# A change to a kernel

A Trainium2 kernel in Tile. Each change is traced through the code before it is run; then its result is given, and at the end why.

## The inputs

From the reference program:

~~~python
D_MODEL = 1024
BATCH = 1
SEQ = 512
DEPTH = 2
GRID_W = 64
CTX_LEN = 256
HEAD_DIM = 128
N_HEADS = D_MODEL // HEAD_DIM
N_KV_HEADS = N_HEADS // 4
Q_GROUP = N_HEADS // N_KV_HEADS
Q_BLOCK = 128
ATTN_SCALE = HEAD_DIM ** -0.5
ROPE_THETA = 10000.0
ROPE_PAIRS = HEAD_DIM // 4
CONV_WIDTH = 31
CONV_CH = D_MODEL
POOL_WINDOWS = (2, 4, 8, 16)
POOL_GROUPS = len(POOL_WINDOWS)
POOL_CH = D_MODEL
POOL_GROUP_CH = POOL_CH // POOL_GROUPS
N_BRANCH = 3
D_FF = 2816
FFN_CONV_WIDTH = 3
N_MOD = 6
ATTN_W = N_HEADS * HEAD_DIM
KV_W = N_KV_HEADS * HEAD_DIM
Q_END = ATTN_W
K_END = Q_END + KV_W
V_END = K_END + KV_W
CONV_END = V_END + 2 * CONV_CH
POOL_END = CONV_END + POOL_CH
D_IN = POOL_END + N_BRANCH * D_MODEL
DEEPNORM_ALPHA = (2 * DEPTH) ** 0.25
DEEPNORM_BETA = (8 * DEPTH) ** -0.25
LN_EPS = 1e-5
RMS_EPS = 1e-6
PLE_DIM = 256
EPS = 1e-6
MLA_HEADS = 4
MLA_Q_RANK = 384
MLA_KV_RANK = 256
MLA_NOPE = 128
MLA_ROPE = 64
MLA_V = 128
MLA_WIDTH = MLA_HEADS * MLA_V
GLA_HEADS = 4
def setup_inputs(seed=0):
    out = dict(first_inputs(seed))
    for name, value in second_inputs(seed + 1).items():
        if name != "x":
            out[name + "_2"] = value
    return out
def setup_inputs(seed=0):
    import zlib
    import numpy as np
    out = dict(_drawn_inputs(seed))
    spreads = {}
    factors = {'ctx': 8.0,
     'c_ctx': 5.424,
     'b_ada': 4.355,
     'b_in': 8.0,
     'q_gain': 8.0,
     'k_gain': 8.0,
     'conv_dw_b': 8.0,
     'conv_ln_g': 8.0,
     'conv_ln_b': 8.0,
     'conv_pw_b': 8.0,
     'pool_scale': 6.181,
     'b_out': 7.228,
     'ffn_dw_b': 8.0,
     'ln_mix_2': 2.744,
     'mla_q_norm_2': 8.0,
     'mla_kv_norm_2': 8.0,
     'gla_b_gate_fwd_2': 3.775,
     'gla_b_gate_bwd_2': 3.639,
     'gla_out_norm_2': 5.497,
     'ple_norm_2': 200.0,
     'final_norm_2': 21.588}
    for name, (base, spread) in spreads.items():
        noise = np.random.default_rng([zlib.crc32(name.encode()), seed]).standard_normal(out[name].shape)
        drawn = base * np.exp(spread * noise) if base else spread * noise
        out[name] = jnp.asarray(drawn.astype(out[name].dtype))
    for name, factor in factors.items():
        out[name] = (out[name] * factor).astype(out[name].dtype)
    return out
~~~

## The kernel

This version passes the check below. Parts that the changes do not touch are left out, as marked.

~~~python
import itertools
from contextlib import ExitStack
import numpy as np
import concourse.bass as bass
import concourse.tile as tile
from concourse import mybir
from concourse.masks import make_identity
F32 = mybir.dt.float32
F32R = mybir.dt.float32r
I32 = mybir.dt.int32
U32 = mybir.dt.uint32
AF = mybir.ActivationFunctionType
ALU = mybir.AluOpType
AX = mybir.AxisListType
PSUM = bass.MemoryType.PSUM
DRAM = bass.MemoryType.DRAM
P = 128
D = 1024
KT = 8
SEQ = 512
CTX = 256
NTOK = SEQ + CTX
DEPTH = 2
FT = 22
FCHS = (4, 4, 4, 4, 6)
LN_EPS = 1e-5
RMS_EPS = 1e-6
ALPHA = (2 * DEPTH) ** 0.25
WINDOWS = (2, 4, 8, 16)
ATTN_SCALE = 128 ** -0.5
COLS1 = [("b_ada", 48), ("b_a", 8), ("b_g", 8), ("b_pool", 8), ("b_gate", 24), ("b_v", 2),
         ("dw_b", 8), ("cln_g", 8), ("cln_b", 8), ("pw_b", 8), ("pool_scale", 8), ("b_out", 8),
         ("ln1_g", 8), ("ln1_b", 8), ("ln2_g", 8), ("ln2_b", 8), ("fdw_b", 22),
# ... lines 34 to 47 left out
CH_KV, CH_Q, CH_AG, CH_POOL, CH_GATE = 0, 2, 6, 14, 18
class W:
    def __init__(self, pieces, kp, mc):
        self.pieces, self.kp, self.mc = pieces, kp, mc
    def part(self, i, k, c0, c1):
        t = self.pieces[k // self.kp][i]
        o = (k % self.kp) * self.mc
        return t[:, o + c0:o + c1]
    def hi(self, k, c0, c1):
        return self.part(0, k, c0, c1)
    def lo(self, k, c0, c1):
        return self.part(1, k, c0, c1)
class Net:
    NA, NB, NT, NU, NW = 25, 13, 12, 0, 5
    NC1, NT1, NW1, NU1, NP1, NB1 = 27, 11, 4, 5, 3, 30
    NC2, NCG, NCM, NG2 = 20, 13, 25, 7
    NWR, NWH = 3, 4
    wprio, cprio = 300, -1500
    wshare_attn, wshare_rest, wshare = 0, 0, 0
    nfirst = (1, 3)
    nrings = (dict(T=12, N="T", Q="T", W=5, U="W", E="X", P="A", KV="A", H="A"),
              dict(T=11, N="T", Q="T", W=4, U=5, E="X", P=3, KV=4, H="A"))
    steps = ("cckkkkggqqqthhhccqqiqiccippppppgtghhhcicqqqiicckkkkpppptppgghhccqqhqcciiippppppggthhchciiipppppp",
             "kkkkqqccggthhccqqiiccppppppggthhccqqiikkkkccppppppggthhccqqiiccppppppggthhcciipppppp")
    steps2 = "00" + "g0g1g" + "01g0" + "0100" + "cccc" + "1rlrm" + "g1g1g1g1" + "v1"
    bprio, sprio = 300, 500
    wshare_mla = 0
    def __init__(self, es, tc, a):
        self.es, self.tc, self.nc, self.a = es, tc, tc.nc, a
        nc = self.nc
        self.n_w, self.npt, self.nps = 0, 0, 0
        self.cst = es.enter_context(tc.tile_pool(name="cst", bufs=1))
        self.wp = es.enter_context(tc.tile_pool(name="wp", bufs=1))
        self.xp = es.enter_context(tc.tile_pool(name="xp", bufs=1))
        self.dr = es.enter_context(tc.tile_pool(name="dr", bufs=1, space=DRAM))
        self.uid = 0
        self.cols2 = []
        for l in range(DEPTH):
            t = self.cst.tile([P, NCOL2], F32, name=f"cols2{l}")
            nc.sync.dma_start(t, a["cols2"][l])
            self.cols2.append(t)
        self.fin = self.cst.tile([P, 8], F32, name="fin")
        nc.sync.dma_start(self.fin, a["final_norm"])
        c = self.cst
        self.ident = c.tile([P, P], F32, name="ident")
        make_identity(nc, self.ident)
        self.ones = c.tile([P, P], F32, name="ones")
        nc.vector.memset(self.ones, 1.0)
        self.nhalf = c.tile([P, 16], F32, name="nhalf")
        nc.vector.memset(self.nhalf, -0.5)
        self.cmean = c.tile([P, P], F32, name="cmean")
        nc.vector.memset(self.cmean, 1.0 / 32)
    def nm(self, s):
        self.uid += 1
        return f"{s}{self.uid}"
    def al(self, role, dt=F32):
        pool, tag, bufs, w = self.roles[role]
        return pool.tile([P, w], dt, tag=tag, bufs=bufs, name=self.nm(tag))
    def A(self, dt=F32):
        return self.al("A", dt)
    def B(self, dt=F32):
        return self.al("B", dt)
    def T(self, dt=F32):
        return self.al("T", dt)[:, :SEQ]
    def U(self, dt=F32):
        return self.al("U", dt)
    def G(self, dt=F32):
        return self.al("G", dt)
    def X(self, dt=F32):
        return self.al("X", dt)
    def S(self, n=16, dt=F32, tag="small"):
        return self.cst.tile([P, 16], dt, tag=tag, bufs=24, name=self.nm("s"))[:, :n]
    def ps(self, tag="pp"):
        while isinstance(self.pstags[tag], str):
            tag = self.pstags[tag]
        pool, bufs, w = self.pstags[tag]
        return pool.tile([P, w], F32, tag=tag, bufs=bufs, name=self.nm(tag))
    def ps2(self, *tags):
        self.nps += 1
        return self.ps(tags[self.nps % len(tags)])
    def rings(self, l, p):
        width = dict(N=512, Q=512, T=512, W=(816, 512)[l], U=(816, 544)[l], E=NTOK, P=NTOK, KV=NTOK, H=(NTOK, 512)[l])
        for r, n in self.nrings[l].items():
            self.roles[r] = self.roles[n] if isinstance(n, str) else (p, r, n, width[r])
    def wload(self, src, kt, mc):
        nc = self.nc
        self.pump()
        kp = min(kt, 1024 // mc)
        pieces = []
        for k0 in range(0, kt, kp):
            n = min(kp, kt - k0) * mc
            raw = self.wp.tile([P, 1024], F32, tag="wr", bufs=self.NWR, name=self.nm("wr"))
            hi = self.wp.tile([P, 1024], F32R, tag="wh", bufs=self.NWH, name=self.nm("wh"))
            lo = self.wp.tile([P, 1024], F32R, tag="wl", bufs=self.NWH, name=self.nm("wl"))
            with self.tc.high_priority(offset=self.wprio):
                nc.sync.dma_start(raw[:, :n].rearrange("p (k m) -> p k m", m=mc), src[:, k0:k0 + n // mc, :])
                nc.scalar.copy(hi[:, :n], raw[:, :n])
                self.n_w += 1
# ... lines 146 to 149 left out
    def mm(self, out, l, r, start, stop):
        return self.nc.tensor.matmul(out, l, r, start=start, stop=stop)
    def proj(self, ps, w, m0, m1, xs, segs, ks=None, start=True, stop=True):
        ks = list(range(len(xs))) if ks is None else ks
        for i, k in enumerate(ks):
            xh, xl = xs[k] if isinstance(xs, list) else xs[k]
            first, last = start and i == 0, stop and i == len(ks) - 1
            wh, wl = w.hi(i, m0, m1), w.lo(i, m0, m1)
            for c0, n in segs:
                self.mm(ps[:m1 - m0, c0:c0 + n], wh, xh[:, c0:c0 + n], first, False)
            for c0, n in segs:
                self.mm(ps[:m1 - m0, c0:c0 + n], wh, xl[:, c0:c0 + n], False, False)
            for c0, n in segs:
                self.mm(ps[:m1 - m0, c0:c0 + n], wl, xh[:, c0:c0 + n], False, last)
    def rsqrt(self, x, n, out=None, scale=1.0):
        y = self.S(n) if out is None else out
        self.nc.gpsimd.tensor_tensor(y, x, self.nhalf[:, :n], ALU.pow)
        if scale != 1.0:
            self.nc.gpsimd.tensor_scalar(y, y, scale, None, op0=ALU.mult)
        return y
    def rms_scale(self, ss, n, d, scale=1.0):
        x = self.S(n)
        self.nc.gpsimd.tensor_scalar(x, ss[:, :n], 1.0 / d, RMS_EPS, op0=ALU.mult, op1=ALU.add)
        return self.rsqrt(x, n, None, scale)
    def bcast_cols(self, ps, r, nt):
        for t in range(nt):
            self.mm(ps[:, t * P:(t + 1) * P], r[:, t:t + 1].broadcast_to([P, P]), self.ident, True, True)
    def in_order(self, ins):
        for a, b in zip(ins, ins[1:]):
            self.tc.add_manual_dep(b.ins, a.ins.name, mybir.DependencyInfo(mybir.DependencyClass.NoSync, mybir.DependencyReason.DATA),
                                   reason="in_order")
    def colsum(self, ps, tiles, n, square=None):
# ... lines 182 to 195 left out
    def ln_center(self, ys, n, tmp):
        nc = self.nc
        s1 = self.ps("st")
        self.colsum(s1, ys, n)
        cp = tmp()
        nc.scalar.activation(cp[:, :n], s1[:, :n], AF.Copy, scale=1.0 / D)
        mb = self.ps("st")
        for c in range(0, n, 512):
            w = min(512, n - c)
            self.mm(mb[:, c:c + w], self.cmean, cp[:, c:c + w], True, True)
        for y in ys:
            nc.vector.tensor_tensor(y, y, mb[:, :n], ALU.subtract)
# ... lines 208 to 214 left out
        pv = self.ps("st")
# ... lines 216 to 220 left out
    def ln(self, ys, n, tmp):
        self.ln_center(ys, n, tmp)
        return self.inv_rms(ys, n, D, LN_EPS, tmp)
    def ln_tile(self, r, n, tag="st"):
        rb = self.ps(tag)
        self.bcast_cols(rb, r, n // P)
        return rb[:, :n]
    def ln_split(self, hi, lo, y, rb, g, b, e):
        nc = self.nc
        nc.vector.scalar_tensor_tensor(e, y, g, rb, ALU.mult, ALU.mult)
        nc.scalar.activation(hi, e, AF.Identity, bias=b)
        nc.vector.scalar_tensor_tensor(lo, e, b, hi.bitcast(F32), ALU.add, ALU.subtract)
    def split(self, hi, lo, t):
        self.nc.scalar.copy(hi, t)
        self.nc.vector.tensor_tensor(lo, t, hi.bitcast(F32), ALU.subtract)
    def pump(self, all=False):
        while self.bg or self.loaded:
            if self.loaded:
                self.ada_step(*self.loaded)
                self.loaded = None
            if self.bg:
                l, p, k, st = self.bg.pop(0)
                raw = self.c1.tile([P, 2048], F32, tag="wa", bufs=1, name=self.nm("wa"))
                self.nc.sync.dma_start(raw, self.a["w_ada"][l, k * P:(k + 1) * P, p[0] * 512:p[0] * 512 + 2048])
                self.loaded = (l, p, k, st, raw)
            if not all:
                return
    def ada_queue(self, l, passes):
        for p in passes:
            st = {}
            self.bg += [(l, p, k, st) for k in range(KT)]
    def ada_step(self, l, chunks, k, st, raw):
        nc = self.nc
        nj = len(chunks)
        if k == 0:
            if l not in self.mods:
                self.mods[l] = self.c1.tile([P, 48, 2], F32, name=f"mods{l}")
            st["acc"] = self.c1.tile([P, 512], F32, tag="adac", bufs=1, name=self.nm("adac"))
        ps, cp = self.ps("ada"), st["acc"]
# ... lines 260 to 269 left out
        pt = self.ps("ada")
        for q in range(4):
            nc.tensor.transpose(pt[:, q * P:q * P + r.stop], cp[r, q * P:(q + 1) * P], self.ident[r, r])
        for j, ch in enumerate(chunks):
            src = pt[:, :512].rearrange("p (q x) -> p q x", q=4)[:, :, 32 * j:32 * j + 2]
            f = slice(4 * ch, 4 * ch + 4)
            nc.vector.tensor_tensor(mods[:, f, :], src, bada[:, f].unsqueeze(2).broadcast_to([P, 4, 2]), ALU.add)
    def col(self, l, name):
        o, w = OFF1[name]
        return self.cols[l][:, o:o + w]
    def mod(self, l, m):
        return self.mods[l][:, m * 8:(m + 1) * 8, :]
    def affine_mod(self, l, ms, mt, g=None, b=None):
        v = self.nc.vector
        G = self.c1.tile([P, 8, 2], F32, tag="aff", bufs=8, name=self.nm("G"))
# ... lines 285 to 287 left out
        Bt = self.c1.tile([P, 8, 2], F32, tag="aff", bufs=8, name=self.nm("Bt"))
# ... lines 289 to 294 left out
    def table(self, l, i):
        nc = self.nc
        g = self.c1.tile([P, P], F32, tag=f"grow{i}", bufs=1, name=self.nm("grow"))
        nc.sync.dma_start(g, self.a["gains"][l:l + 1, i * P:(i + 1) * P].broadcast_to([P, P]))
        gb = g.unsqueeze(1).broadcast_to([P, 4, P])
        out = []
        for src in ("rope_cos", "rope_sin"):
            t = self.al("N")[:, :SEQ]
            nc.sync.dma_start(t, self.a[src])
            tv = t.rearrange("p (t d) -> p t d", t=4)
            nc.gpsimd.tensor_tensor(tv, tv, gb, ALU.mult)
            out.append(t)
        return out[0], out[1], g
    def norm_rope(self, ps, pvw, brow, nh, tp, tab, ss):
        nc = self.nc
        n = 2 * nh * P
# ... lines 311 to 331 left out
    def tok_proj(self, ps, w, xs, c0, m0=0):
        for j in range(2):
            c = c0 + j * P
            o = ps[:, j * 256:(j + 1) * 256]
            for k in range(len(xs)):
                xh, xl = xs[k]
                self.mm(o, xh[:, c:c + P], w.hi(k, m0, m0 + 256), k == 0, False)
                self.mm(o, xh[:, c:c + P], w.lo(k, m0, m0 + 256), False, False)
                self.mm(o, xl[:, c:c + P], w.hi(k, m0, m0 + 256), False, k == len(xs) - 1)
    def kv(self, l, j, toks, out):
        nc = self.nc
        tab = self.table(l, 1)
        w = self.wload(self.a["w_in"][l, CH_KV + j], KT, 256)
        brow = self.c1.tile([P, 256], F32, tag="brow", bufs=2, name=self.nm("brow"))
        nc.sync.dma_start(brow[:, :P], self.a["b_rows"][l:l + 1, 1024 + j * P:1024 + (j + 1) * P].broadcast_to([P, P]))
        vh, vl = self.al("KV", F32R), self.al("KV", F32R)
        kh, kl = self.al("KV", F32R), self.al("KV", F32R)
        ss = self.S(6)
        os = []
        for tp in range(3):
            ps = self.ps("pp")
            self.tok_proj(ps, w, *toks[tp])
            pv = ps[:, :512].rearrange("p (t h d) -> p t h d", t=2, h=2)
            vv = pv[:, :, 1, :]
            dst = slice(2 * tp * P, (2 * tp + 2) * P)
            hv = vh[:, dst].rearrange("p (t d) -> p t d", t=2)
            nc.scalar.copy(hv, vv)
            nc.vector.tensor_tensor(vl[:, dst].rearrange("p (t d) -> p t d", t=2), vv, hv.bitcast(F32), ALU.subtract)
            os.append(self.norm_rope(ps, pv[:, :, 0:1, :], brow[:, :P], 1, tp, tab, ss[:, 2 * tp:2 * tp + 2]))
            yield
        r = self.rms_scale(ss, 6, 128)
        for tp in range(3):
            o = os[tp]
            for i in range(2):
                nc.scalar.activation(o[:, i * P:(i + 1) * P], o[:, i * P:(i + 1) * P], AF.Copy, scale=r[:, 2 * tp + i:2 * tp + i + 1])
            pt = self.ps("pt")
            for i in range(2):
                nc.tensor.transpose(pt[:, i * P:(i + 1) * P], o[:, i * P:(i + 1) * P], self.ident)
            self.split(kh[:, tp * 256:tp * 256 + 256], kl[:, tp * 256:tp * 256 + 256], pt[:, :256])
        out["kv", j] = kh, kl, vh, vl
        yield
    def qproj(self, l, hp, toks, tab, ntp, out):
        nc = self.nc
        w = self.wload(self.a["w_in"][l, CH_Q + hp], KT, 256)
        brow = self.c1.tile([P, 256], F32, tag="brow", bufs=2, name=self.nm("brow"))
        nc.sync.dma_start(brow, self.a["b_rows"][l:l + 1, hp * 256:(hp + 1) * 256].broadcast_to([P, 256]))
        ss = self.S(12)
        os = []
        for tp in range(ntp):
            ps = self.ps("pp")
            self.tok_proj(ps, w, *toks[tp])
            pv = ps[:, :512].rearrange("p (t h d) -> p t h d", t=2, h=2)
            os.append(self.norm_rope(ps, pv, brow, 2, tp, tab, ss[:, 4 * tp:4 * tp + 4]))
            if tp == ntp - 1:
                out["qn", hp] = os, ss
            yield
    def qtrans(self, os, ss):
        nc = self.nc
        qs = []
        for o in os:
            pt = self.ps("pt")
            for t in range(2):
                for h in range(2):
                    nc.tensor.transpose(pt[:, h * 256 + t * P:h * 256 + (t + 1) * P],
                                        o[:, (t * 2 + h) * P:(t * 2 + h + 1) * P], self.ident)
            qh, ql = self.al("Q", F32R)[:, :SEQ], self.al("Q", F32R)[:, :SEQ]
            self.split(qh, ql, pt[:, :512])
            qs.append((qh, ql))
        n = 4 * len(os)
        return qs, self.rms_scale(ss, n, 128, ATTN_SCALE)
    def softmax(self, ps, n, sc, out):
        nc = self.nc
        nm = self.S(1, tag="sx")
        nc.vector.tensor_reduce(nm, ps[:, :n], AX.X, ALU.max, negate=True)
        nb = self.S(1, tag="sx")
        nc.vector.tensor_tensor(nb, nm, sc, ALU.mult)
        sm = self.S(1, tag="sx")
        nc.scalar.activation(out, ps[:, :n], AF.Exp, bias=nb, scale=sc, accum_out=sm)
        rs = self.S(1, tag="sx")
        nc.vector.reciprocal(rs, sm)
        nc.scalar.activation(out, out, AF.Copy, scale=rs)
    def head(self, l, h, ntp, out):
        nc = self.nc
        kh, kl, vh, vl = out["kv", h // 4]
        qs, sc = out["q", h // 2]
        th = out["gate", h // 2][h % 2]
        hd = h % 2
        m = self.X()
        bv = self.col(l, "b_v")[:, h // 4:h // 4 + 1]
        for tp in range(ntp):
            qh, ql = qs[tp]
            k0, nk = (0, NTOK) if tp < 2 else (SEQ, CTX)
            pr = []
            for j in range(2):
                c = hd * 256 + j * P
                ps = self.ps("ps")
                segs = [(0, 512, 0), (512, 256, 512)] if tp < 2 else [(512, 256, 0)]
                for lq, rk, st, sp in ((qh, kh, True, False), (qh, kl, False, False), (ql, kh, False, True)):
                    for kc, n, oc in segs:
                        self.mm(ps[:, oc:oc + n], lq[:, c:c + P], rk[:, kc:kc + n], st, sp)
                p = self.al("P")
                self.softmax(ps, nk, sc[:, 4 * tp + 2 * j + hd:4 * tp + 2 * j + hd + 1], p[:, :nk])
                pr.append(p)
            po = self.ps("pv")
            nkt = nk // P
            for kk in range(0, nkt, 2):
                pt = self.ps("pt")
                for i in range(2):
                    for j in range(2):
                        nc.tensor.transpose(pt[:, i * 256 + j * P:i * 256 + (j + 1) * P],
                                            pr[j][:, (kk + i) * P:(kk + i + 1) * P], self.ident)
                ph, pl = self.T(F32R), self.T(F32R)
                self.split(ph, pl, pt[:, :512])
                for i in range(2):
                    kt = kk + i + k0 // P
                    first, last = kk + i == 0, kk + i == nkt - 1
                    vs = slice(kt * P, (kt + 1) * P)
                    ss = slice(i * 256, (i + 1) * 256)
                    self.mm(po[:, :256], vh[:, vs], ph[:, ss], first, False)
                    self.mm(po[:, :256], vh[:, vs], pl[:, ss], False, False)
                    self.mm(po[:, :256], vl[:, vs], ph[:, ss], False, last)
            c = slice(tp * 256, (tp + 1) * 256)
            nc.scalar.activation(m[:, c], po[:, :256], AF.Identity, bias=bv)
            nc.vector.scalar_tensor_tensor(m[:, c], th[:, c], 1.0, m[:, c], ALU.add, ALU.mult)
            if tp == ntp - 1:
                out["m", h] = m
            yield
    def gate(self, *args):
        out = []
        for _ in self.gate_steps(*args, out):
            pass
        return out
    def gate_steps(self, l, i, pr, hs, segs, n, role, out):
        nc = self.nc
        w = self.wload(self.a["w_in"][l, CH_GATE + 4 * i + pr], KT, 256)
        for t in range(2):
            ps = self.ps("pp")
            self.proj(ps, w, t * P, (t + 1) * P, hs, segs)
            th = self.al(role)
            c = i * 8 + 2 * pr + t
            nc.scalar.activation(th[:, :n], ps[:, :n], AF.Tanh, bias=self.hb[:, c:c + 1], scale=0.5)
            out.append(th)
            yield
    def conv_in(self, l, t, hs, segs, yd):
# ... lines 476 to 483 left out
        for o, (c0, sn) in zip(offs, segs):
            nc.scalar.activation(gl[:, o:o + sn], pa[:, c0:c0 + sn], AF.Identity, bias=self.col(l, "b_a")[:, t:t + 1])
        yield
        pg = self.ps("pp")
        self.proj(pg, w, P, 2 * P, hs, segs)
        th = self.al("E")
        nc.scalar.activation(th[:, :n], pg[:, :n], AF.Tanh, bias=self.hbg[:, t:t + 1], scale=0.5)
        for o, (c0, sn) in zip(offs, segs):
            g = gl[:, o:o + sn]
            nc.vector.scalar_tensor_tensor(g, th[:, c0:c0 + sn], 1.0, g, ALU.add, ALU.mult)
        with tc.high_priority(offset=self.cprio):
            no = tot - 30
            y = self.al("W")[:, :no]
            ws = self.cw[:, t * 31:(t + 1) * 31]
            nc.vector.tensor_scalar(y, gl[:, 0:no], ws[:, 0:1], self.col(l, "dw_b")[:, t:t + 1], op0=ALU.mult, op1=ALU.add)
            for i in range(1, 31):
                nc.vector.scalar_tensor_tensor(y, gl[:, i:i + no], ws[:, i:i + 1], y, ALU.mult, ALU.add)
# ... lines 501 to 503 left out
    def padded(self, segs, pad):
        offs, o = [], pad
        for _, sn in segs:
            offs.append(o)
            o += sn + pad
        return offs, o
    def zero_pads(self, t, segs, offs, tot):
        a = 0
        for o, (_, sn) in zip(offs, segs):
            self.nc.gpsimd.memset(t[:, a:o], 0.0)
            a = o + sn
        self.nc.gpsimd.memset(t[:, a:tot], 0.0)
    def pool_branch(self, l, g, hs, segs, out, md):
        nc = self.nc
        w = self.wload(self.a["w_in"][l, CH_POOL + g], KT, 256)
        win = WINDOWS[g]
        n = sum(s[1] for s in segs)
        xs = []
        for i in range(2):
            c = 2 * g + i
            ps = self.ps("pp")
            self.proj(ps, w, i * P, (i + 1) * P, hs, segs)
            ph, pl = self.al("H", F32R), self.al("H", F32R)
            offs, tot = self.padded(segs, 8)
            u, f, oth = self.U(), self.U(), None
            self.zero_pads(u, segs, offs, tot)
            for o, (c0, sn) in zip(offs, segs):
                nc.scalar.activation(u[:, o:o + sn], ps[:, c0:c0 + sn], AF.Identity, bias=self.col(l, "b_pool")[:, c:c + 1])
            ext = win // 2 - 1
            a0, a1 = 8 - ext, tot - 8 + ext
            nc.gpsimd.tensor_tensor(f[:, a0:a1], u[:, a0 - 1:a1 - 1], u[:, a0:a1], ALU.add)
            cur, wd = f, 2
            while wd < win:
                h = wd // 2
                a0, a1 = a0 + h, a1 - h
                if oth is None:
                    oth = self.U()
                nc.gpsimd.tensor_tensor(oth[:, a0:a1], cur[:, a0 - h:a1 - h], cur[:, a0 + h:a1 + h], ALU.add)
                cur, oth = oth, cur
                wd *= 2
            hw = win // 2
            for o, (_, sn) in zip(offs, segs):
                nc.gpsimd.tensor_tensor(cur[:, o:o + hw], cur[:, o:o + hw], self.edge[:, g * 16:g * 16 + hw], ALU.mult)
                if hw > 1:
                    nc.gpsimd.tensor_tensor(cur[:, o + sn - hw + 1:o + sn], cur[:, o + sn - hw + 1:o + sn],
                                            self.edge[:, g * 16 + 8:g * 16 + 8 + hw - 1], ALU.mult)
            p = cur[:, 8:tot - 8]
            nc.vector.scalar_tensor_tensor(p, p, 1.0 / win, u[:, 8:tot - 8], ALU.mult, ALU.subtract)
            for o, (c0, sn) in zip(offs, segs):
                self.split(ph[:, c0:c0 + sn], pl[:, c0:c0 + sn], cur[:, o:o + sn])
            xs.append((ph, pl))
            yield
        ths = []
        yield from self.gate_steps(l, 2, g, hs, segs, n, "E", ths)
        w = self.wload(self.a["pool_w"][l, g], 2, 256)
        for i in range(2):
            c = 2 * g + i
            ps = self.ps("pp")
            self.proj(ps, w, i * P, (i + 1) * P, xs, segs)
            th = ths[i]
            sc = self.col(l, "pool_scale")[:, c:c + 1]
            nc.scalar.activation(th[:, :n], th[:, :n], AF.Identity, scale=sc, bias=sc)
            nc.vector.tensor_tensor(th[:, :n], ps[:, :n], th[:, :n], ALU.mult)
            m = out["m", c]
            nc.gpsimd.tensor_tensor(m[:, :n], m[:, :n], th[:, :n], ALU.add)
            nc.sync.dma_start(md[c][:, :n], m[:, :n])
            yield
    def mixer(self, l, xsrc, hs, toks, region):
        nc, tc = self.nc, self.tc
        last = l == DEPTH - 1
        segs = [(0, SEQ)] if last else [(0, SEQ), (SEQ, CTX)]
        ntp = 2 if last else 3
        n = SEQ if last else NTOK
        self.hb = self.c1.tile([P, 24], F32, tag="hb", bufs=1, name=self.nm("hb"))
        nc.vector.tensor_scalar(self.hb, self.col(l, "b_gate"), 0.5, None, op0=ALU.mult)
        self.hbg = self.c1.tile([P, 8], F32, tag="hbg", bufs=1, name=self.nm("hbg"))
        nc.vector.tensor_scalar(self.hbg, self.col(l, "b_g"), 0.5, None, op0=ALU.mult)
        self.cw = self.c1.tile([P, 248], F32, tag="cw", bufs=1, name=self.nm("cw"))
        nc.vector.tensor_scalar(self.cw, self.col(l, "dw_w"), 0.5, None, op0=ALU.mult)
        md = [self.dr.tile([P, NTOK], F32, name=self.nm("md")) for _ in range(KT)]
        yd = [self.dr.tile([P, NTOK], F32, name=self.nm("yd")) for _ in range(KT)]
        self.wshare = self.wshare_attn
        tab = self.table(l, 0)
        o = {}
        def transposed():
            for hp in range(4):
                o["q", hp] = self.qtrans(*o["qn", hp])
                yield
        def gates0():
            for hp in range(4):
                o["gate", hp] = []
                yield from self.gate_steps(l, 0, hp, hs, segs, n, "X", o["gate", hp])
        chain = itertools.chain.from_iterable
        streams = {
            "k": chain(self.kv(l, j, toks, o) for j in range(2)),
            "q": chain(self.qproj(l, hp, toks, tab, ntp, o) for hp in range(4)),
            "t": transposed(),
            "g": gates0(),
            "h": chain(self.head(l, h, ntp, o) for h in range(0, 8, 2)),
            "i": chain(self.head(l, h, ntp, o) for h in range(1, 8, 2)),
            "c": chain(self.conv_in(l, t, hs, segs, yd) for t in range(KT)),
            "p": chain(self.pool_branch(l, g, hs, segs, o, md) for g in range(4)),
        }
        for step in self.steps[l].replace(" ", ""):
            next(streams[step])
        region(2)
        self.wshare = self.wshare_rest
        ys = []
        for t in range(KT):
            y = self.B()
            nc.sync.dma_start(y[:, :n], yd[t][:, :n])
            ys.append(y)
        yv = [y[:, :n] for y in ys]
        rb = self.ln_tile(self.ln(yv, n, self.B), n)
        gates = [self.gate(l, 1, pr, hs, segs, n, "GT") for pr in range(4)]
        ms = []
        for t in range(KT):
            m = self.X()
            nc.sync.dma_start(m[:, :n], md[t][:, :n])
            ms.append(m)
        vs = []
        for t in range(KT):
            y = ys[t]
            nc.vector.scalar_tensor_tensor(y[:, :n], y[:, :n], self.col(l, "cln_g")[:, t:t + 1], rb, ALU.mult, ALU.mult)
            nc.scalar.activation(y[:, :n], y[:, :n], AF.Identity, bias=self.col(l, "cln_b")[:, t:t + 1])
            th = self.B()
            nc.scalar.activation(th[:, :n], y[:, :n], AF.Tanh, scale=0.5)
            nc.vector.scalar_tensor_tensor(th[:, :n], th[:, :n], 1.0, y[:, :n], ALU.add, ALU.mult)
            vh, vl = self.al("AB"[t // 4], F32R), self.al("AB"[t // 4], F32R)
            self.split(vh[:, :n], vl[:, :n], th[:, :n])
            vs.append((vh, vl))
        mh = []
        for pr in range(4):
            ths = gates[pr]
            w = self.wload(self.a["conv_pw"][l, pr], KT, 256)
            for i in range(2):
                c = 2 * pr + i
                ps = self.ps("pp")
                self.proj(ps, w, i * P, (i + 1) * P, vs, segs)
                o = self.B()
                nc.scalar.activation(o[:, :n], ps[:, :n], AF.Identity, bias=self.col(l, "pw_b")[:, c:c + 1], scale=0.5)
                nc.vector.scalar_tensor_tensor(o[:, :n], ths[i][:, :n], 1.0, o[:, :n], ALU.add, ALU.mult)
                (nc.vector if c == KT - 1 else nc.gpsimd).tensor_tensor(ms[c][:, :n], ms[c][:, :n], o[:, :n], ALU.add)
            if pr >= 2:
                for t in (r_(0, 6) if pr == 2 else r_(6, 8)):
                    a, b = self.A(F32R), self.A(F32R)
                    for c0, sn in segs:
                        self.split(a[:, c0:c0 + sn], b[:, c0:c0 + sn], ms[t][:, c0:c0 + sn])
                    mh.append((a, b))
        return mh
    def out_ffn(self, l, xsrc, mh, norm=None):
        nc, tc = self.nc, self.tc
        last = l == DEPTH - 1
        segs = [(0, SEQ)] if last else [(0, SEQ), (SEQ, CTX)]
        bsegs = [(0, 256), (256, 256)] if last else segs
        n = SEQ if last else NTOK
        def gsel(c0):
            return 1 if c0 >= SEQ else 0
        g2 = self.c1.tile([P, 8, 2], F32, tag="aff", bufs=8, name=self.nm("g2"))
        nc.vector.tensor_scalar(g2, self.mod(l, 2), 0.5, None, op0=ALU.mult)
        gb = self.c1.tile([P, 8, 2], F32, tag="aff", bufs=8, name=self.nm("gb"))
        nc.vector.tensor_tensor(gb, self.mod(l, 2), self.col(l, "b_out").unsqueeze(2).broadcast_to([P, 8, 2]), ALU.mult)
        xs = []
        if norm is not None:
# ... lines 668 to 670 left out
            an = self.c1.tile([P, 8], F32, name=self.nm("an"))
            nc.vector.tensor_scalar(an, g, ALPHA, None, op0=ALU.mult)
            nc.vector.scalar_tensor_tensor(gb, b.unsqueeze(2).broadcast_to([P, 8, 2]), ALPHA, gb, ALU.mult, ALU.add)
        for t in range(KT):
# ... lines 675 to 678 left out
            for s, (c0, sn) in enumerate(segs):
                nc.scalar.activation(x[:, c0:c0 + sn], x[:, c0:c0 + sn], AF.Identity, bias=gb[:, t, s:s + 1],
                                     scale=1.0 if norm is not None else ALPHA)
            xs.append(x)
        G2, B2 = self.affine_mod(l, 4, 3, self.col(l, "ln1_g"), self.col(l, "ln1_b"))
        ag = self.c1.tile([P, 2, 8], F32, tag="ag", bufs=1, name=self.nm("ag"))
        nc.vector.tensor_scalar(ag[:, 0, :], self.col(l, "ln1_g"), ALPHA, None, op0=ALU.mult)
        nc.vector.tensor_scalar(ag[:, 1, :], self.col(l, "ln1_b"), ALPHA, None, op0=ALU.mult)
        h2 = [(None, None)] * KT
        resid = []
# ... lines 689 to 709 left out
        g5 = self.c1.tile([P, 8, 2], F32, tag="aff", bufs=8, name=self.nm("g5"))
# ... lines 711 to 741 left out
    def ffn_first(self, l, h2, bsegs, segs, n):
        nf = self.nfirst[l]
        pss = []
        for s, sg in enumerate(bsegs):
            for f in range(nf):
                w = self.wload(self.a["w_up"][l, f], KT, 256)
                for i in range(2):
                    if s == 0:
                        pss.append(self.ps("pp"))
                    self.proj(pss[2 * f + i], w, i * P, (i + 1) * P, h2, [sg])
        return [self.ffn_act(l, f, pss[2 * f], pss[2 * f + 1], segs, n) for f in range(nf)]
    def ffn_up(self, l, f, h2, segs, n):
        w = self.wload(self.a["w_up"][l, f], KT, 256)
        pa, pu = self.ps("pp"), self.ps("pp")
        self.proj(pa, w, 0, P, h2, segs)
        self.proj(pu, w, P, 2 * P, h2, segs)
        return self.ffn_act(l, f, pa, pu, segs, n)
    def ffn_act(self, l, f, pa, pu, segs, n):
        nc = self.nc
        cw = self.col(l, "fdw_w")[:, 3 * f:3 * f + 3]
# ... lines 762 to 767 left out
        th = self.B()
# ... lines 769 to 774 left out
    def block1(self, es1):
        nc, tc, a = self.nc, self.tc, self.a
        self.c1 = es1.enter_context(tc.tile_pool(name="c1", bufs=1))
        self.bg, self.loaded = [], None
        self.mods = {}
        cT = self.c1.tile([P, KT, 2], F32, name="cT")
# ... lines 781 to 783 left out
        for l in range(DEPTH):
            c = self.c1.tile([P, NCOL1], F32, name=f"cols{l}")
            nc.sync.dma_start(c, a["cols1"][l])
            self.cols.append(c)
        self.edge = self.c1.tile([P, 64], F32, name="edge")
        nc.sync.dma_start(self.edge, a["edge"].broadcast_to([P, 64]))
        cth = self.c1.tile([P, KT, 2], F32, name="cth")
        nc.scalar.activation(cth, cT, AF.Tanh, scale=0.5)
        self.csil = self.c1.tile([P, KT, 32], F32, name="csil")
# ... lines 793 to 795 left out
        X = (self.xp, "X", 8, NTOK)
# ... lines 797 to 799 left out
        def opened(cm):
            p = cm.__enter__()
            reg.append(cm)
            return p
        def closed():
            while reg:
                reg.pop().__exit__(None, None, None)
        with ExitStack() as es:
            ap = es.enter_context(tc.tile_pool(name="ap", bufs=1))
            A = (ap, "A", self.NA, NTOK)
            self.roles = {"A": A, "B": X, "X": X, "GT": A}
            def region(i):
                closed()
                p = opened(tc.tile_pool(name=f"R{i}", bufs=1, reuse_waits="tile"))
                ps = opened(tc.tile_pool(name=f"P0{i}", bufs=1, space=PSUM, reuse_waits="tile"))
                if i == 0:
                    self.pstags = {"pp": (ps, 2, 1024), "ada": (ps, 4, 512)}
                    self.roles["Z"] = (p, "Z", 8, 1024)
                elif i == 1:
                    self.pstags = {"pp": (ps, 2, 1024), "ps": (ps, 1, 1024), "pt": (ps, 1, 512), "pv": (ps, 1, 512)}
                    self.pstags["ada"] = "pv"
                    self.rings(0, p)
                else:
                    self.pstags = {"pp": (ps, 3, 1024), "st": (ps, 1, 1024)}
                    self.pstags["ada"] = "st"
                    self.roles["B"] = (p, "B", self.NB, NTOK)
# ... lines 826 to 828 left out
            for half in range(2):
# ... lines 830 to 836 left out
                G = self.c1.tile([P, 4, 2], F32, name=f"g0{half}")
# ... lines 838 to 857 left out
        xd = [self.dr.tile([P, SEQ], F32, name=self.nm("xd")) for _ in range(KT)]
        with ExitStack() as es:
            cp = es.enter_context(tc.tile_pool(name="cp", bufs=1, reuse_waits="tile"))
            C = (cp, "C", self.NC1, 512)
            self.roles = {"A": C, "B": C, "C": C, "X": X}
            def region(i):
                closed()
                p = opened(tc.tile_pool(name=f"R1{i}", bufs=1, reuse_waits="tile"))
                ps = opened(tc.tile_pool(name=f"P1{i}", bufs=1, space=PSUM, reuse_waits="tile"))
                if i == 1:
                    self.pstags = {"pp": (ps, 3, 512), "ps": (ps, 1, 1024), "pt": (ps, 2, 512), "pv": (ps, 1, 512)}
                    self.rings(1, p)
                else:
                    self.pstags = {"pp": (ps, 6, 512), "st": (ps, 2, 512)}
                    self.roles["B"] = self.roles["GT"] = (p, "B", self.NB1, 512)
# ... lines 873 to 878 left out
                    rb = self.ln_tile(r, sn, "pt")
# ... lines 880 to 891 left out
            rld = self.dr.tile([P, SEQ], F32, name="rld")
# ... lines 893 to 898 left out
            ps = opened(tc.tile_pool(name="P12", bufs=1, space=PSUM, reuse_waits="tile"))
# ... lines 900 to 930 left out
    def trig(self):
        nc = self.nc
        v = nc.vector
        inv = self.cst.tile([P, 2], F32, name="inv")
# ... lines 935 to 962 left out
    def C(self, dt=F32):
        return self.al("C", dt)
    def M(self, dt=F32):
        return self.al("M", dt)
    def L(self, dt=F32):
        return self.al("L", dt)
    def col2(self, l, name):
        o, w = OFF2[name]
        return self.cols2[l][:, o:o + w]
    def bcast_tile(self, r, rb):
        pb = self.ps("pv")
        self.bcast_cols(pb, r, 4)
        self.nc.scalar.copy(rb, pb)
        return rb
# ... lines 977 to 994 left out
    def halves(self, srcs, xs, evac, after=None):
        for c0 in (0, 256):
            for ci, src in enumerate(srcs):
                w = self.wload(src, KT, 256)
                for i in range(2):
                    ps = self.ps("pp")
                    self.proj(ps, w, i * P, (i + 1) * P, xs, [(c0, 256)])
                    evac(2 * ci + i, ps[:, c0:c0 + 256], slice(c0, c0 + 256))
            if after is not None:
                after(c0, 256)
    def block2(self, h):
        nc, tc, a = self.nc, self.tc, self.a
        with ExitStack() as es:
            ps = es.enter_context(tc.tile_pool(name="ps2", bufs=1, space=PSUM, reuse_waits="tile"))
# ... lines 1009 to 1011 left out
            cp = self.c2 = es.enter_context(tc.tile_pool(name="cp2", bufs=1, reuse_waits="tile"))
# ... lines 1013 to 1027 left out
            self.scan_m = cp.tile([P, SEQ], F32, name="scan_m")
# ... lines 1029 to 1036 left out
    def final(self, h, c0, n):
        nc = self.nc
        hv = [h[t][:, c0:c0 + n] for t in range(KT)]
        r = self.inv_rms(hv, n, D, RMS_EPS, self.C)
        pb = self.ps("st")
        self.bcast_cols(pb, r, n // P)
        for t in range(KT):
            o = self.C()
            nc.vector.scalar_tensor_tensor(o[:, :n], hv[t], self.fin[:, t:t + 1], pb[:, :n], ALU.mult, ALU.mult)
            nc.sync.dma_start(self.a["out"][t][:, c0:c0 + n], o[:, :n])
    def lowrank_in(self, ps, g, ab, c, acc, r0, first, last):
        nc = self.nc
        a, b = ab[0][:, c], ab[1][:, c]
        nc.scalar.activation(a, ps, AF.Identity, scale=g)
        nc.vector.scalar_tensor_tensor(b, ps, g, a.bitcast(F32), ALU.mult, ALU.subtract)
        sq = self.M()[:, :c.stop - c.start]
        nc.scalar.activation(sq, ps, AF.Square)
        self.mm(acc[r0:r0 + 32, c], self.ones[:, :32], sq, first, last)
    def lowrank_scale(self, cp, r0, r1, r, d):
        nc = self.nc
        pv = self.ps("pv")
# ... lines 1058 to 1082 left out
    def rope_turn(self, own, sw, al):
        nc = self.nc
        for i, c in enumerate((slice(0, 256), slice(256, 512))):
            nc.vector.tensor_tensor(own[:, c], own[:, c], self.cos[i], ALU.mult)
            nc.vector.tensor_tensor(sw[:, c], sw[:, c], self.sin[i], ALU.mult)
        nc.vector.tensor_tensor(own, own, sw, ALU.add)
        a, b = al(F32R), al(F32R)
        self.split(a, b, own)
        return a, b
    def layer2(self, l, h, st):
# ... lines 1093 to 1096 left out
        def pj(w, i):
            ps = self.ps("pp")
            self.proj(ps, w, i * P, (i + 1) * P, hn, S4)
            return ps
# ... lines 1101 to 1104 left out
        acc = self.ps("pv")
# ... lines 1106 to 1108 left out
        def evac0(t, ps, c):
            if t == 1:
                self.lowrank_in(ps, self.col2(l, "q_norm")[:, 0:1], cq[0], c, acc, 0, True, True)
            else:
                o = qk[t - 2] if t else sm
                nc.vector.scalar_tensor_tensor(o[:, c], ps, 0.125 if t in (2, 3) else 1.0, rb[:, c], ALU.mult, ALU.mult)
                if t == 0 and c.start:
                    next(gla[0])
        def values(c0, n):
            for ci in range(2):
                w = self.wload(W2[l, 5 + ci], KT, 256)
                ps = self.ps("pp")
                self.tok_proj(ps, w, hn, c0)
                for j in range(2):
                    t = c0 // P + j
                    nc.scalar.activation(gv[t][:, ci * 256:(ci + 1) * 256], ps[:, j * 256:(j + 1) * 256], AF.Copy, scale=r[:, t:t + 1])
        self.halves([W2[l, 2], W2[l, 0], W2[l, 1]], hn, evac0, values)
        def out_gates():
            for ci in (2, 3, 0, 1):
                w = self.wload(W2[l, 7 + ci], KT, 256)
                for i in range(2):
# ... lines 1130 to 1134 left out
                    d = self.dr.tile([P, SEQ], F32, name=self.nm("sgd"))
# ... lines 1136 to 1138 left out
        def lowrank():
            w = self.wload(W2[l, 3], KT, 256)
            for i in range(2):
                cq.append((self.C(F32R), self.C(F32R)))
                self.lowrank_in(pj(w, i), self.col2(l, "q_norm")[:, i + 1:i + 2], cq[-1], slice(0, SEQ), acc, 32 * i + 32, True, True)
                yield
            w = self.wload(W2[l, 4], KT, 256)
            for i in range(2):
                ckv.append((self.C(F32R), self.C(F32R)))
                self.lowrank_in(pj(w, i), self.col2(l, "kv_norm")[:, i:i + 1], ckv[-1], slice(0, SEQ), acc, 96, i == 0, i == 1)
                yield
        kr = []
        def key_rope():
            rows = self.rope_rows(sm, 64, self.C)
            yield
            kr.append(self.rope_turn(*rows, self.M))
            yield
        ms, sc = [None] * KT, {}
        def scales():
            cp = self.M()
            nc.scalar.copy(cp, acc)
            rq = self.lowrank_scale(cp, 0, 96, r, 384)
            sc["q"] = self.S(4)
            nc.vector.tensor_scalar(sc["q"], rq, 192.0 ** -0.5, None, op0=ALU.mult)
            sc["kv"] = self.lowrank_scale(cp, 96, 128, r, 256)
            sc["kvb"] = self.bcast_tile(sc["kv"], self.c2.tile([P, SEQ], F32, tag="rkb", bufs=1, name=self.nm("rkb")))
            yield
# ... lines 1166 to 1174 left out
        def evac(t, ps, c):
            nc.vector.scalar_tensor_tensor(h[t][:, c], ps, 0.5, h[t][:, c], ALU.mult, ALU.add)
# ... lines 1177 to 1179 left out
        def evac2(t, ps, c):
            z = self.C()
            nc.vector.tensor_tensor(z[:, :256], ps, st2["rb"][:, c], ALU.mult)
            nc.scalar.activation(z[:, :256], z[:, :256], AF.Tanh, scale=0.5)
            nc.vector.scalar_tensor_tensor(z[:, :256], z[:, :256], 1.0, pts[t][:, c], ALU.add, ALU.mult)
            nc.gpsimd.tensor_tensor(h[t][:, c], h[t][:, c], z[:, :256], ALU.add)
# ... lines 1186 to 1191 left out
    def gla(self, l, j, q, k, sm, gv, sgd, md, al):
# ... lines 1193 to 1207 left out
        s.activation(e, e, AF.Ln, bias=1.0)
# ... lines 1209 to 1215 left out
        for d in range(2):
# ... lines 1217 to 1226 left out
            E = self.M()
# ... lines 1228 to 1291 left out
        ss = self.S(8)
# ... lines 1293 to 1328 left out
        for hh in range(2):
# ... lines 1330 to 1341 left out
            dd = self.dr.tile([P, SEQ], F32, name=self.nm("gmd"))
# ... lines 1343 to 1345 left out
    def mla(self, l, cq, ckv, kr, sc, sgd, md, ms, pts):
# ... lines 1347 to 1351 left out
        def query_rows():
            w = self.wload(a["w_uq"][l, 2], 3, 256)
            rows = []
            for i in range(2):
                ps = self.ps("pp")
                self.proj(ps, w, i * P, (i + 1) * P, cq, S4)
                rows.append(self.rope_rows(ps, P, self.M))
            return rows
# ... lines 1360 to 1375 left out
        def scores(h, tp):
# ... lines 1377 to 1384 left out
                ps = self.ps("ps")
# ... lines 1386 to 1394 left out
            return pr
        def weighted(h, tp, pr, sg):
            po = self.ps("pv")
            for kk in range(0, 4, 2):
                self.npt += 1
                pt = self.ps(("pt", "ga", "gb")[self.npt % 3])
# ... lines 1401 to 1415 left out
        def linear_head(hd):
            t = self.C()
            nc.sync.dma_start(t, md[hd])
            x, y = self.L(F32R), self.L(F32R)
            self.split(x, y, t)
            ms[hd] = (x, y)
# ... lines 1422 to 1425 left out
        vs = []
# ... lines 1427 to 1444 left out
        pr = scores(*units[0])
        for (h, tp), then in zip(units, units[1:] + [None]):
# ... lines 1447 to 1466 left out
            yield
def col(v):
    return np.ascontiguousarray(v.reshape(-1, P).T)
def pack(w, order, mc):
    k = w.shape[0]
    w = w[:, order].reshape(k // P, P, len(order) // mc, mc)
    return np.ascontiguousarray(w.transpose(2, 1, 0, 3))
def r_(a, b):
    return list(range(a, b))
def prepare(inp):
# ... lines 1477 to 1538 left out
        cols.append(np.concatenate([col(d[nm]) for nm, _ in COLS2], 1))
# ... lines 1540 to 1545 left out
    out["maskb"] = np.ascontiguousarray(np.tile(np.concatenate([mf.T, mf.T], 1), (2, 1)))
# ... lines 1547 to 1565 left out
def kernel(**inputs):
# ... lines 1567 to 1570 left out
    a = {n: nc.dram_tensor(n, v.shape, mybir.dt.from_np(v.dtype), kind="ExternalInput").ap() for n, v in arrays.items()}
    a["out"] = nc.dram_tensor("out", (KT, P, SEQ), F32, kind="ExternalOutput").ap()
# ... lines 1573 to 1581 left out
~~~

## The check

Each version is built for the chip and then run in the instruction-level simulator with its race detector on. The run must end, and the outputs must be finite and agree with the reference within bounds. A version can fail by a data race, a semaphore race, a deadlock, NaN or inf, wrong values, a read of memory that it has not written, or a refusal by the build. The simulator fills memory that was never written with NaN and refuses most reads of bytes that still belong to an earlier tile. Tile gives a tile its slot at its first write; tiles of one tag take their slots in the order in which the code first writes them, while other ready work may be reordered; a deadlock over slots is found when the kernel is built.

## Change 1, to the kernel above

~~~diff
--- before.py
+++ after.py
@@ -66,9 +66,9 @@
     wshare_attn, wshare_rest, wshare = 0, 0, 0
     nfirst = (1, 3)
     nrings = (dict(T=12, N="T", Q="T", W=5, U="W", E="X", P="A", KV="A", H="A"),
-              dict(T=11, N="T", Q="T", W=4, U=5, E="X", P=3, KV=4, H="A"))
-    steps = ("cckkkkggqqqthhhccqqiqiccippppppgtghhhcicqqqiicckkkkpppptppgghhccqqhqcciiippppppggthhchciiipppppp",
-             "kkkkqqccggthhccqqiiccppppppggthhccqqiikkkkccppppppggthhccqqiiccppppppggthhcciipppppp")
+              dict(T=11, N="T", Q="T", W=4, U=5, E="X", P=4, KV=4, H="A"))
+    steps = ("cckkkkggqqqccthqhqhqcicgigithphphqicciqpiqppkkpkkgcgcthphphqciciqpiqpppggthphphcicicicpppppppppp",
+             "kkkkqqccggccthqhqcicgigthphqpcicqippkkkkppggthphqpcicqippccppggthphpcicippccpppppppp")
     steps2 = "00" + "g0g1g" + "01g0" + "0100" + "cccc" + "1rlrm" + "g1g1g1g1" + "v1"
     bprio, sprio = 300, 500
     wshare_mla = 0
@@ -411,13 +411,10 @@
         nc.vector.reciprocal(rs, sm)
         nc.scalar.activation(out, out, AF.Copy, scale=rs)
     def head(self, l, h, ntp, out):
-        nc = self.nc
         kh, kl, vh, vl = out["kv", h // 4]
         qs, sc = out["q", h // 2]
-        th = out["gate", h // 2][h % 2]
         hd = h % 2
         m = self.X()
-        bv = self.col(l, "b_v")[:, h // 4:h // 4 + 1]
         for tp in range(ntp):
             qh, ql = qs[tp]
             k0, nk = (0, NTOK) if tp < 2 else (SEQ, CTX)
@@ -432,30 +429,36 @@
                 p = self.al("P")
                 self.softmax(ps, nk, sc[:, 4 * tp + 2 * j + hd:4 * tp + 2 * j + hd + 1], p[:, :nk])
                 pr.append(p)
-            po = self.ps("pv")
-            nkt = nk // P
-            for kk in range(0, nkt, 2):
-                pt = self.ps("pt")
-                for i in range(2):
-                    for j in range(2):
-                        nc.tensor.transpose(pt[:, i * 256 + j * P:i * 256 + (j + 1) * P],
-                                            pr[j][:, (kk + i) * P:(kk + i + 1) * P], self.ident)
-                ph, pl = self.T(F32R), self.T(F32R)
-                self.split(ph, pl, pt[:, :512])
-                for i in range(2):
-                    kt = kk + i + k0 // P
-                    first, last = kk + i == 0, kk + i == nkt - 1
-                    vs = slice(kt * P, (kt + 1) * P)
-                    ss = slice(i * 256, (i + 1) * 256)
-                    self.mm(po[:, :256], vh[:, vs], ph[:, ss], first, False)
-                    self.mm(po[:, :256], vh[:, vs], pl[:, ss], False, False)
-                    self.mm(po[:, :256], vl[:, vs], ph[:, ss], False, last)
-            c = slice(tp * 256, (tp + 1) * 256)
-            nc.scalar.activation(m[:, c], po[:, :256], AF.Identity, bias=bv)
-            nc.vector.scalar_tensor_tensor(m[:, c], th[:, c], 1.0, m[:, c], ALU.add, ALU.mult)
-            if tp == ntp - 1:
-                out["m", h] = m
+            self.later.append((l, h, ntp, out, m, tp, pr, k0, nk))
             yield
+    def head_sums(self, l, h, ntp, out, m, tp, pr, k0, nk):
+        nc = self.nc
+        kh, kl, vh, vl = out["kv", h // 4]
+        th = out["gate", h // 2][h % 2]
+        bv = self.col(l, "b_v")[:, h // 4:h // 4 + 1]
+        po = self.ps("pv")
+        nkt = nk // P
+        for kk in range(0, nkt, 2):
+            pt = self.ps("pt")
+            for i in range(2):
+                for j in range(2):
+                    nc.tensor.transpose(pt[:, i * 256 + j * P:i * 256 + (j + 1) * P],
+                                        pr[j][:, (kk + i) * P:(kk + i + 1) * P], self.ident)
+            ph, pl = self.T(F32R), self.T(F32R)
+            self.split(ph, pl, pt[:, :512])
+            for i in range(2):
+                kt = kk + i + k0 // P
+                first, last = kk + i == 0, kk + i == nkt - 1
+                vs = slice(kt * P, (kt + 1) * P)
+                ss = slice(i * 256, (i + 1) * 256)
+                self.mm(po[:, :256], vh[:, vs], ph[:, ss], first, False)
+                self.mm(po[:, :256], vh[:, vs], pl[:, ss], False, False)
+                self.mm(po[:, :256], vl[:, vs], ph[:, ss], False, last)
+        c = slice(tp * 256, (tp + 1) * 256)
+        nc.scalar.activation(m[:, c], po[:, :256], AF.Identity, bias=bv)
+        nc.vector.scalar_tensor_tensor(m[:, c], th[:, c], 1.0, m[:, c], ALU.add, ALU.mult)
+        if tp == ntp - 1:
+            out["m", h] = m
     def gate(self, *args):
         out = []
         for _ in self.gate_steps(*args, out):
@@ -584,6 +587,7 @@
         yd = [self.dr.tile([P, NTOK], F32, name=self.nm("yd")) for _ in range(KT)]
         self.wshare = self.wshare_attn
         tab = self.table(l, 0)
+        self.later = []
         o = {}
         def transposed():
             for hp in range(4):
@@ -605,7 +609,12 @@
             "p": chain(self.pool_branch(l, g, hs, segs, o, md) for g in range(4)),
         }
         for step in self.steps[l].replace(" ", ""):
+            sums, self.later = self.later, []
             next(streams[step])
+            for x in sums:
+                self.head_sums(*x)
+        for x in self.later:
+            self.head_sums(*x)
         region(2)
         self.wshare = self.wshare_rest
         ys = []
~~~

### Trace

1. The diff, in order.
- `nrings[1]`: P goes from 3 to 4. Layer 0 keeps `P="A", KV="A", H="A"`.
- `steps`: both strings are reordered, so `p` steps now fall between `h` and `i` steps.
- `head`: keeps the scores and softmax (PSUM `ps`, role P) and appends to `self.later`.
- `head_sums`: takes over `pv`, `pt`, the T tiles, and the bias and gate into `m` (tag X).
- `mixer`: `self.later = []`. The sums of a step run after the next step, with a flush before `region(2)`.

2. Does every generator get its full count in layer 0? Yields are k 4 per j, q 3 per pair, t 1, g 2, h/i 3 per head, and p 6 per group (2 + 2 + 2). The new string has k 8, q 12, t 4, g 8, h 12, i 12, p 24 and c 16. Each count matches, taking two yields per conv tile (`conv_in` is partly left out).

3. Are names written before they are read? `out["q",0]` comes from the first `t`, after `qqq`. The third `q` after it sets `qn,1`, before the second `t`. `kv,1` is complete after `kkpkk`, before the third `t`, and heads 4 and 5 follow. Gate pairs 0 to 3 all stand before their heads. For `out["m", c]`: group 0 reads m0 and m1 at its fifth and sixth `p`, after heads 0 and 1. Group 1 reads m2 and m3 at the eleventh and twelfth, after heads 2 and 3. The last `i` is followed by `c`, after which its sums set m7, and ten `p` steps follow. No KeyError arises.

4. Deferral never spans two head steps: no `h` or `i` is adjacent to another in either string. `i t h` runs the sums after `t`. So `pr` holds two P tiles at a time in code order.

5. X ring, 8 slots, layer 0. The peak is m0 to m3 with the two gate tiles of a pool group, or three m with gates and one conv `th`: about 6. `m` is first written in `head_sums`, so its slot is taken later than before. The capacity is enough.

6. Ring W, 5 slots, is shared with U. Pool needs u, f and oth. Conv adds its y and probably one more (the allocation of `gl` is left out). No `p` lies between the two steps of one conv tile. No overrun shows here.

7. Tag A, 25 slots, layer 0, is shared by P, KV and H. What stays live? `hs` is 8 hi/lo pairs of NTOK width. `norm_in` and parts of `block1` are left out, but 16 such tiles fit neither X (8) nor the closed region, and they must last until `gates = [self.gate(l, 1, ...)]`, whose 8 GT tiles are also tag A. 16 + 8 = 24 fits 25 and agrees with NA. KV adds `vh, vl, kh, kl` = 4, for 20.

8. Did the old order put H and P together? There `ippppppg` and `kkkkpppptppgg` finish each pool group before the next head step. Heads peak at 16 + 4 + 2 = 22 and pool at 16 + 4 + 4 = 24. Both fit.

9. The new order after the second `t`: `h p h p h q i c c i q p i q p p k k p`. The first `p` takes ph and pl (H), and the second takes two more. These four are `xs`, read last by the `proj` of the sixth `p`, after `kk`. So throughout the third `h` and all three `i` steps, A holds 16 + 4 + 4 = 24, and kv0 is needed by head 3. One slot is left, and each head step wants two P tiles.

10. At the second `p`: hs 16, kv 4, H 2 and P 2 make 24; ph makes 25 and pl would be the 26th. The deferred sums can be scheduled ahead of pl, since they need only `pv`, `pt` and T. They release P, so this place alone may resolve. The third `h` has nk = 256 and a single `pt`, so both transposes of `pr[0]` may run before `pr[1]` exists. Whether that is scheduled depends on how the builder orders TensorE writes to one tile. It is left open.

11. First `i` of head 3: tp = 0, nk = 768, nkt = 6. `pr[0]` takes slot 25. `pr[1]` needs a 26th. Can `pr[0]` be released? Its last read is at kk = 4. Tag `pt` has 1 buffer in region 1, so the kk = 2 tile needs the kk = 0 tile free. That takes `self.split(ph, pl, pt[:, :512])`, which reads columns written from `pr[1]`. `pr[1]` is unwritten, so `pr[0]` stays.

12. Could H be released by running ahead to the sixth `p`? The sums of this `i` contain the first write of m3, `nc.scalar.activation(m[:, c], po...)`, tag X. It waits for `po`, hence for `pr[1]`. First writes within a tag follow code order. The `th` tiles of the third and fourth `p` (`gate_steps` with role "E", which is X) come later, so they cannot take slots.
Those Tanh evacuations then leave their `pp` tiles occupied. `pp` has 2 buffers, so the two gate tiles alone fill it, and the projections of the fifth and sixth `p`, the last readers of H, have no PSUM slot. H cannot be released.

13. Other holders: kv0 is read by head 3's own remaining sums, and `hs` by later projections and gates. Neither can go first. The cycle is `pr[1]` → slot held by H → sixth `p` → `pp` → X order → m3 → `pr[1]`.

14. Layer 1: P has its own 4 slots and KV its own 4; H goes to ring C with 27. The enlarged P there likely meets the need. Layer 0 received no such room.

15. Weighing: names, counts and X are sound, and the moved reads follow their writers. The shared A ring of layer 0 needs 26 slots of 25 during head 3, with no reordering that frees one. The remaining doubt is the unseen allocation of `hs`. The forecast is a deadlock over slots, found at the build.

Verdict before the run: it deadlocks (chance of passing: 12 in 100).

### Result

The version deadlocked.

~~~text
DeadlockException: Deadlock detected!
Tile grow1919_13023 (needed by I-13024, InstDMACopy from kernel.py::298) is waiting for a slot of tag 'grow0' of pool 'c1' (bufs=1); all of that tag's slots are held by grow80_328.
Tile hb1900_13001 (needed by I-13002, InstTensorScalarPtr from kernel.py::581) is waiting for a slot of tag 'hb' of pool 'c1' (bufs=1); all of that tag's slots are held by hb61_306.
Tile hbg1901_13003 (needed by I-13004, InstTensorScalarPtr from kernel.py::583) is waiting for a slot of tag 'hbg' of pool 'c1' (bufs=1); all of that tag's slots are held by hbg62_308.
Tile cw1902_13005 (needed by I-13006, InstTensorScalarPtr from kernel.py::585) is waiting for a slot of tag 'cw' of pool 'c1' (bufs=1); all of that tag's slots are held by cw63_310.
Tile ag2865_18074 (needed by I-18075, InstTensorScalarPtr from kernel.py::694) is waiting for a slot of tag 'ag' of pool 'c1' (bufs=1); all of that tag's slots are held by ag1212_7661.
Tile grow1922_13031 (needed by I-13032, InstDMACopy from kernel.py::298) is waiting for a slot of tag 'grow1' of pool 'c1' (bufs=1); all of that tag's slots are held by grow559_3291.
Tile brow712_4235 (needed by I-4236, InstDMACopy from kernel.py::377) is waiting for a slot of tag 'brow' of pool 'c1' (bufs=2); all of that tag's slots are held by brow450_2565, brow570_3319.
Tile ps461_2648 (needed by I-2649, InstMatmult from kernel.py::151) is waiting for a slot of tag 'ps' of pool 'P01' (bufs=1); all of that tag's slots are held by ps435_2530.
Tile A436_2534 (needed by I-2540, InstActivation from kernel.py::409) is waiting for a slot of tag 'A' of pool 'ap' (bufs=25); all of that tag's slots are held by A108_523, A109_524, A110_525, A111_526, A20_170, A21_171, A23_179, A24_180, A26_188, A27_189, A29_197, A30_198, A388_2303, A389_2304, A415_2451, A416_2452, A430_2520, A50_264, A51_265, A53_273, A54_274, A56_282, A57_283, A59_291, A60_292.
[cut]
~~~

## Trying a fix

Steps 9 and 15 found it. Step 10's open case, head 2's third `h`, is the stop: A430 is `pr[0]`, waiting A436 `pr[1]`; A388, A389, A415, A416 are H. One more A slot is needed; `NWR` pays, preserving the interleaving. The message is cut.

~~~diff
--- before.py
+++ after.py
@@ -59,8 +59,8 @@
         return self.part(1, k, c0, c1)
 class Net:
-    NA, NB, NT, NU, NW = 25, 13, 12, 0, 5
+    NA, NB, NT, NU, NW = 26, 13, 12, 0, 5
     NC1, NT1, NW1, NU1, NP1, NB1 = 27, 11, 4, 5, 3, 30
     NC2, NCG, NCM, NG2 = 20, 13, 25, 7
-    NWR, NWH = 3, 4
+    NWR, NWH = 2, 4
     wprio, cprio = 300, -1500
     wshare_attn, wshare_rest, wshare = 0, 0, 0
~~~

With 26 slots, 16 inputs, 4 KV, 4 H and 2 P fit together, so A436 is written, the sums run and P is released. Later groups reach the same count, since kv0 ends before kv1 is filled. The slot costs 3 KiB per partition; one `wr` buffer less returns 4 KiB, and each staging tile is likely short-lived. The remaining risk is a hidden wait in X, T or W through left-out lines. Chance of passing: 74 in 100.

The patched version passed the check.

The run confirms that layer 0 builds, orders and computes correctly with 26 A slots; the patched version was not run on a chip. `NA` cures the shortage and keeps the interleaving and the deferred sums. One `wr` staging buffer is given up. Neither hunk was tested alone, so the need for `NWR` 2 is not proven. A separate ring for H would be another place to mend; it was not tried.

## Why change 1 failed

First writes within one tag follow code order, as the stated check says, so a later tile cannot pass the one that waits, and the last reader of H lies behind such writes. Before the change each pool group finished before the next head step, so its four H tiles never stood beside two P tiles of a head. The patch supplies the missing slot rather than silencing the check.

On a chip. The build stops while the instructions are being ordered, so no program exists and nothing reaches a chip.

The trace in hindsight. The forecast was right. Steps 7 and 9 decided it: 16 + 4 + 4 leaves one slot for two P tiles.

Step 15 counts rightly, but it places the shortage later than the stop: "needs 26 slots of 25 during head 3". The tile that gets no slot is wanted during head 2, at its third `h`, before any `i` of head 3; the earlier 26th in code order, `pl` of the second `p`, did get one. Steps 11 to 13 follow that later place, and the run never got so far.

Step 10 counted the second `p` correctly and left the third `h` open, which the message settles. It also bears out step 7 on `hs`: sixteen early A tiles are held. The patched version passes with exactly the 26 slots that step 15 counts.

Steps 7 and 15 rest on the left-out allocation of `hs`, step 6 on that of `gl`.

To carry over. When a change interleaves generators whose roles share one ring, add up the live tiles of every role at each step of the new order, starting from the first step where the groups overlap. Then check whether the last reader of a held tile lies behind the first write that waits.
